# A change to a kernel

A Trainium2 kernel in raw Bass. Each change is traced through the code before it is run; then its result is given, and at the end why.

## The inputs

From the reference program:

~~~python
D_MODEL = 1024
BATCH = 1
SEQ = 256
DEPTH = 2
EPS = 1e-6
GRID_W = 64
D_MIX = D_MODEL
HEAD_DIM = 64
ATT_HEADS = (D_MIX // 2) // HEAD_DIM
ATT_KV_HEADS = 2
ATT_GROUP = ATT_HEADS // ATT_KV_HEADS
ATT_WIDTH = ATT_HEADS * HEAD_DIM
KV_WIDTH = ATT_KV_HEADS * HEAD_DIM
ATT_SCALE = HEAD_DIM ** -0.5
Q_BLOCK = 128
ROPE_THETA = 10000.0
ROPE_AXIS_DIM = HEAD_DIM // 2
HGRN_WIDTH = D_MIX // 4
HGRN_DK = 64
HGRN_DV = 64
HGRN_HEADS = HGRN_WIDTH // HGRN_DV
HGRN_CHUNK = 16
CONV_WIDTH = D_MIX - ATT_WIDTH - HGRN_WIDTH
CONV_KERNEL = 31
CONV_PAD = (CONV_KERNEL - 1) // 2
D_FF = 4 * D_MODEL
IN_COLS = ATT_WIDTH + 2 * KV_WIDTH + 5 * HGRN_WIDTH + 2 * CONV_WIDTH
N_A_LAYERS = DEPTH // 2
N_B_LAYERS = DEPTH - N_A_LAYERS
DN_ALPHA = (2.0 * DEPTH) ** 0.25
DN_BETA = (8.0 * DEPTH) ** -0.25
LN_EPS = 1e-5
HEAD_NORM_EPS = 1e-6
MIX_WIDTH = D_MODEL
MEM_LEN = 256
MEM_HEADS = 4
MEM_HEAD_DIM = D_MODEL // 16
MEM_WIDTH = MEM_HEADS * MEM_HEAD_DIM
GLA_HEADS = 4
GLA_GATE_RANK = 16
def setup_inputs(seed=0):
    out = dict(first_inputs(seed))
    for name, value in second_inputs(seed + 1).items():
        if name != "x":
            out[name + "_2"] = value
    return out
def setup_inputs(seed=0):
    import zlib
    import numpy as np
    out = dict(_drawn_inputs(seed))
    spreads = {}
    factors = {'q_norm': 5.952,
     'k_norm': 6.797,
     'conv_ln_b': 4.442,
     'a_b_gate_2': 8.0,
     'a_norm_g_2': 21.918}
    for name, (base, spread) in spreads.items():
        noise = np.random.default_rng([zlib.crc32(name.encode()), seed]).standard_normal(out[name].shape)
        drawn = base * np.exp(spread * noise) if base else spread * noise
        out[name] = jnp.asarray(drawn.astype(out[name].dtype))
    for name, factor in factors.items():
        out[name] = (out[name] * factor).astype(out[name].dtype)
    return out
~~~

## The kernel

This version passes the check below. Parts that the changes do not touch are left out, as marked.

~~~python
from contextlib import ExitStack
import numpy as np
import concourse.bass as bass
from concourse import mybir
F32 = mybir.dt.float32
BF16 = mybir.dt.bfloat16
F32R = mybir.dt.float32r
I32 = mybir.dt.int32
U32 = mybir.dt.uint32
ALU = mybir.AluOpType
ACT = mybir.ActivationFunctionType
AX = mybir.AxisListType
P = 128
TOK = 256
TT = TOK // P
D = 1024
KT = D // P
DEPTH = 2
# ... lines 19 to 32 left out
DN_ALPHA = (2.0 * DEPTH) ** 0.25
NEG = -1.0e30
KEYS = 128
PH = 8
TOPK = 16
FULL, NARROW = 4, 4
CANDS = FULL * TOPK + (TOPK - FULL) * NARROW
PAIRS = KEYS // 2
CHUNKS = 4
BC = KEYS // CHUNKS
# ... lines 43 to 48 stand in the diff
N_MIX2, N_WQ, N_DENSE, N_SHARED = [11, 10], 8, 2 * PAIRS, 6
N_SECOND = [m + N_OUT + N_WQ + N_DENSE for m in N_MIX2]
HP_FIRST = [N_MEM + l * N_FIRST for l in range(DEPTH)]
HP_SHARED = N_MEM + DEPTH * N_FIRST + N_SECOND[0]
HP_SECOND = [N_MEM + DEPTH * N_FIRST, HP_SHARED + N_SHARED]
HP_DENSE = [HP_SECOND[l] + N_MIX2[l] + N_OUT + N_WQ for l in range(DEPTH)]
N_HP = HP_SECOND[1] + N_SECOND[1]
def u_at(s):
    return s if s < AHEAD else 2 * s - 1
def v_at(s):
    return AHEAD + s if s < AHEAD - 1 else min(2 * s + 2, N_DENSE - 1)
CONST = {}
# ... lines 61 to 67 stand in the diff
PAR = {}
_c = 0
for _n, _w in (("norm_mix", 8), ("norm_mlp", 8), ("qg", 1), ("kg", 1), ("ng", 2), ("cw", 62), ("cb", 2),
               ("lng", 2), ("lnb", 2)):
    PAR[_n] = (_c, _c + _w)
    _c += _w
N_PAR = _c
class Steps:
    def __init__(self, eng, own):
        self.eng, self.own, self.count = eng, own, {}
    def mark(self, ins, s=None, n=1):
        s = self.own if s is None else s
        self.count[s.name] = self.count.get(s.name, 0) + n
        ins.then_inc(s, n)
        return self.count[s.name]
    def step(self, ins, s=None):
        s = self.own if s is None else s
        self.eng.wait_ge(s, self.mark(ins, s))
def build(nc, stream, x_in, mem_in, const_in, par_in, lb_in, par2_in, wg2_in, mask_in, rows_in, sk_in, out):
    ctx = ExitStack()
    with ctx:
        sems = {}
        def sem(name):
            if name not in sems:
                sems[name] = ctx.enter_context(nc.semaphore(name))
            return sems[name]
        cursor = [(nc.sbuf_base + 63) // 64 * 64]
        end = nc.sbuf_usable_end // 64 * 64
        def at(name, shape, dt=F32, off=None):
            size = int(np.prod(shape[1:])) * (2 if dt == BF16 else 4)
            o = cursor[0] if off is None else off
            if off is None:
                cursor[0] += (size + 63) // 64 * 64
            assert o + size <= end, (name, o + size, end)
            return nc.alloc_sbuf_tensor_at(name, list(shape), dt, offset=o)
# ... lines 103 to 108 left out
        CST = at("cst", [P, N_CONST])
        SMALL = at("small", [P, 112])
        X = at("x", [P, TT, D])
        mix0 = cursor[0]
        LBS = at("lbs", [P, 16], off=end - 64)
        PR = at("pr", [P, DEPTH, N_PAR], off=end - 64 - 704)
        LB = at("lb", [P, DEPTH, 2, 2, 2], off=end - 64 - 704 - 64)
        top = end - 64 - 704 - 64
# ... lines 117 to 119 left out
        MIXF = at("mixf", [P, KT, TOK], off=cursor[0] - 8192)
# ... lines 121 to 133 left out
        ST = [at("st0", [P, 2, NCH, HEAD]), at("st1", [P, 2, NCH, HEAD], off=mix0)]
# ... lines 135 to 140 left out
        XS = at("xs", [P, TT, D], off=r1)
        QK2 = at("qk2", [P, 5, TOK], off=r1)
        QK3 = at("qk3", [P, 5, TOK], off=r1 + 5 * TOK * 4)
        PM = at("pm", [P, 2, 2, TOK], off=r1)
        PT = at("pt", [P, 2, 2, TOK], off=r1 + 4096)
        KVM = at("kvm", [P, 1024], off=mix0)
        HH = at("hh", [P, 32, TOK], F32R, off=mix0)
        HL = at("hl", [P, 32, TOK], F32R, off=mix0 + 32768)
        RB = at("rb", [P, 2, 2 * TOK], off=mix0 + 65536)
# ... lines 150 to 152 left out
        def cst(name):
            a, b = CONST[name]
            return CST[:, a:b]
# ... lines 156 to 158 left out
        def flat(t):
            return t.rearrange("p a b -> p (a b)")
        def v16(t):
            return t.rearrange("p (a c) -> p a c", c=CHUNK)
        cursor[0] = mix0
# ... lines 164 to 170 left out
        GO2 = at("go2", [P, TT, 768], off=both)
        GSQ = at("gsq", [P, GLA_V], off=both + 6144)
# ... lines 173 to 177 left out
        KTD = at("ktd", [P, 4, TOK], off=cursor[0] - 4096)
        GO = at("go", [P, TT, 768], off=cursor[0] - 4096)
        RG = at("rg", [P, TT, 768], off=cursor[0] + 2048)
        B = at("b", [P, 4, TOK])
        KE = at("ke", [P, 4, TOK])
        SM = at("sm", [P, 4, TOK], off=cursor[0] - 4096)
# ... lines 184 to 190 left out
        assert cursor[0] <= end
        EXA = at("exa", [P, 4, TOK], off=both - 8192)
        EXB = at("exb", [P, 4, TOK], off=both - 4096)
# ... lines 194 to 201 left out
        assert cursor[0] <= end
        cursor[0] = mix0
        TFX = at("tfx", [P, 2, TT * PH, TOPK, TOPK], BF16, off=mix0)
        QP = at("qp", [P, 2 * PH, TOK])
        CD2 = at("cd2", [P, PH, CANDS], off=cursor[0])
        EQ = at("eq", [P, TT * PH, TOPK, TOPK], BF16, off=cursor[0] + 8192)
        SC = at("sc", [P, TT, 2 * PH, KEYS])
        S2 = at("s2", [P, TT, 2 * PH, KEYS], off=cursor[0])
        cd0 = cursor[0]
        CD = at("cd", [P, TT, PH, CANDS])
        BK = at("bk", [P, 4, TT * PH * TOPK], U32)
        BF = at("bf", [P, 4, TT * PH * TOPK])
        WIDE = at("wide", [P, TT * PH * TOPK])
        assert cursor[0] <= cd0 + 16384
        cursor[0] = cd0 + 16384
        TS = at("ts", [P, TT, 2 * PH, TOPK])
        TI = at("ti", [P, TT, 2 * PH, TOPK], U32)
        TF = at("tf", [P, TT, 2 * PH, TOPK])
        BS = at("bs", [P, TT * PH, TOPK])
        GX = at("gx", [P, TT * PH, TOPK])
        BJ = at("bj", [P, TT, PH, TOPK], U32)
        JF = at("jf", [P, 2, TT * PH, TOPK], BF16)
        GSUM = at("gsum", [P, TT * PH])
        SEL = at("sel", [P, 3, TT, PH * TOPK])
        SK = at("sk", [P, 2, KEYS])
        HA = at("ha", [P, AHEAD, 512])
        assert cursor[0] <= end
        x0 = mix0 - 8192
        PF = at("pf", [P, TOK], off=x0)
        PB = at("pb", [P, 2, TOK], BF16, off=x0 + 1024)
        EQB = at("eqb", [P, BC, TPS], BF16, off=x0 + 2048)
        OB = at("ob", [P, 3, BC, TPS], BF16, off=x0 + 3072)
        GS = at("gs", [P, 3, TOK], BF16, off=x0 + 6144)
        IOT = at("iot", [P, KEYS, TPS], BF16, off=cst0 + 4 * CONST["blk"][0])
        cursor[0] = mix0
        G = [at(f"g{i}", [P, BC, TOK]) for i in range(2)]
        g1 = mix0 + 4 * BC * TOK
        GA = at("ga", [P, AHEAD, 512], off=g1)
        OA2 = at("oa2", [P, KEYS, TPS], BF16, off=g1 + 16384)
        OB2 = at("ob2", [P, 3, BC, TPS], BF16, off=g1 + 16384 + 4096)
        GE = at("ge", [P, 2, 512])
        AH = [at(f"ah{i}", [P, 512], F32R) for i in range(2)]
        AL = [at(f"al{i}", [P, 512], F32R) for i in range(2)]
# ... lines 245 to 250 stand in the diff
        UC = [[M[0], M[1]], [PS[0], PS[1]]]
        mem_scr = nc.dram_tensor("mem_kv_scratch", [DEPTH, P, 1024], F32).ap()
        raw_loaded = [sem(f"raw_loaded{i}") for i in range(SLOTS)]
        bank_free = [sem(f"bank_free{i}") for i in range(4)]
        hi_ready, lo_ready, hp_used = sem("hi_ready"), sem("lo_ready"), sem("hp_used")
        read_out = [True] * N_HP
        for l in range(DEPTH):
            for i in range(N_DOWN - 4):
                read_out[HP_FIRST[l] + N_IN + N_OUT + N_UP + i] = False
# ... lines 260 to 263 left out
        def evicted(eng, i, it=0):
# ... lines 265 to 284 left out
        def attention_act(act, a, g0, heads, scale, dst, part, PM=PM, PT=PT, between=lambda n: None, panel=lambda n: None):
# ... lines 286 to 293 left out
            for n in range(heads):
# ... lines 295 to 299 left out
                for qt in range(2):
                    ins = act.activation(PM[:, g % 2, qt, :], M[g % 2][:, 256 * qt:256 * qt + 256], ACT.Exp,
                                         scale=scale, bias=SMALL[:, c + 2 + qt:c + 3 + qt], accum_out=SMALL[:, c + 4 + qt:c + 5 + qt])
# ... lines 303 to 311 left out
        def _(act):
            a = Steps(act, sem("act_step"))
            nxt = [0]
            def hi(i, it=0):
                act.wait_ge(raw_loaded[i % SLOTS], 16 * (i // SLOTS + 1) + it * 16)
                if i >= SLOTS:
                    act.wait_ge(hp_used, i + 1 - SLOTS + it * SLOTS)
# ... lines 319 to 338 left out
            def rms_rows(junk):
                for tt in range(TT):
                    a.step(act.activation(junk[:, tt, :], X[:, tt, :], ACT.Square, accum_out=SMALL[:, tt:tt + 1]))
                rstd(SMALL[:, 2:4], SMALL[:, 0:2], D, EPS, sem("row_rstd"))
# ... lines 343 to 352 left out
            for l in range(DEPTH):
# ... lines 354 to 356 left out
                for i in (2 * l, 2 * l + 1):
                    act.wait_ge(hp_used, i + 1)
# ... lines 359 to 363 left out
            for l in range(DEPTH):
                h0 = HP_FIRST[l]
# ... lines 366 to 370 left out
                act.wait_ge(hp_used, h0)
                xh_evict(1 + 2 * l, lambda k: par(l, "norm_mix", k))
                dst = [VR, Q, (E, 0), (E, 1), GT, AC, EG, None, (QK, 0), (QK, 2)]
                if l == 0:
                    act.wait_ge(sem("kvm_stored"), 16 * DEPTH)
                for u in range(N_IN):
                    hi_to(h0 + u + 4)
                    i = h0 + u
                    act.wait_ge(hp_used, i + 1)
# ... lines 380 to 399 left out
                for n in range(2 * CONV_K):
# ... lines 401 to 403 left out
                    a.mark(act.activation(DG[:, n % 4, :], cst("ident"), ACT.Copy, scale=par(l, "cw", n)), sem("diag_ready"))
# ... lines 405 to 435 left out
                with act.Fori(0, N_UP // 4) as it:
                    for u in range(4):
                        hi(h1 + u + 3, it)
                        act.wait_ge(hp_used, h1 + u + 1 + it * 4)
# ... lines 440 to 446 left out
            for l in range(DEPTH):
                s0 = HP_SECOND[l]
                act.wait_ge(sem("x_ready"), 2 * l + 1)
                act.wait_ge(hp_used, HP_SHARED if l > 0 else s0)
# ... lines 451 to 455 left out
                if l > 0:
                    for u in range(N_SHARED):
                        hi_to(HP_SHARED + u + 4)
                        i = HP_SHARED + u
                        act.wait_ge(hp_used, i + 1)
# ... lines 461 to 466 left out
                def mixing_panel(u):
                    hi_to(s0 + u + 4)
                    i = s0 + u
                    act.wait_ge(hp_used, i + 1)
# ... lines 471 to 506 left out
                if l == 0:
# ... lines 508 to 515 left out
                    for ch in range(4):
# ... lines 517 to 521 left out
                        for h in range(4):
                            c = 48 + 4 * (ch // 2) + h
                            ins = act.activation(GSQ[rows, :], GO[rows, ch // 2, GLA_V * h:GLA_V * h + GLA_V], ACT.Square, accum_out=SMALL[rows, c:c + 1])
                            a.step(ins)
                    rstd(SMALL[:, 48:56], SMALL[:, 48:56], GLA_V, EPS, sem("grs_ready"))
# ... lines 527 to 531 left out
                else:
# ... lines 533 to 539 left out
                    for n in range(2 * SLOT_H):
                        act.wait_ge(sem("dnb_ready"), n + 1)
                        c = 48 + 2 * (n % 2)
                        a.mark(act.activation(S3[:, n % 2, :], S3[:, n % 2, :], ACT.Exp, scale=KEYS ** -0.5, bias=SMALL[:, c:c + 1],
                                              accum_out=SMALL[:, c + 1:c + 2]), sem("dexp_ready"))
# ... lines 545 to 556 left out
                rstd(SMALL[:, 60:62], SMALL[:, 56:60].rearrange("p (t k) -> p t k", k=2)[:, :, 1], 1, LN_EPS, sem("ln_rstd"))
                def head_scores(h):
                    act.wait_ge(sem("keysc_done"), PH * l + h + 1)
                    a.mark(act.activation(SC[:, :, 2 * h:2 * h + 2, :], M[h % 4][:].rearrange("p (t s k) -> p t s k", t=TT, s=2), ACT.Copy), sem("keysc_ready"))
                act.wait_ge(sem("x_ready"), 2 * l + 2)
                act.dma_start(x_scr, X[:]).then_inc(sem("x_spilled"), 16)
# ... lines 563 to 565 left out
                for u in range(N_WQ):
                    hi_to(w0 + u + 4)
                    i = w0 + u
                    act.wait_ge(hp_used, i + 1)
# ... lines 570 to 572 left out
                head_scores(PH - 1)
                d0 = w0 + N_WQ
                for s in range(AHEAD):
                    hi_to(d0 + s + 4)
                    act.wait_ge(hp_used, d0 + s + 1)
                    act.activation(HA[:, s, :], PS[s % 2][:], ACT.Copy).then_inc(sem("ahead_copied"), 1)
                    if s >= AHEAD - 4:
                        side, tt = divmod(s - AHEAD + 4, 2)
                        act.wait_ge(sem("tf_ready"), l + 1)
                        a.mark(act.activation(TFX[:, side, PH * tt:PH * tt + PH, :, :],
                                              TF[:, tt].rearrange("p (h s) k -> p h s k", s=2)[:, :, side, :].unsqueeze(3).to_broadcast([P, PH, TOPK, TOPK]),
                                              ACT.Copy), sem("tfx_ready"))
                act.wait_ge(sem("gx_shifted"), l + 1)
                a.step(act.activation(flat(GX[:]), flat(GX[:]), ACT.Exp), sem("gx_ready"))
                act.wait_ge(sem("selt_done"), l + 1)
# ... lines 588 to 594 stand in the diff
                    act.activation(G[q % 2][:, :, bass.ds(it * (per * TPS) + TPS * k, TPS)].rearrange("p b t -> p t b"),
                                   PS[2 + k % 2][:].rearrange("p (t b) -> p t b", b=BC), ACT.Copy).then_inc(sem("table_ready"), 1)
                def gelu(s, it=0):
                    act.wait_ge(hp_used, d0 + u_at(s) + 1 + it * 4)
                    act.wait_ge(sem("al_ready"), s00 + s - 1 + it * 2)
                    act.activation(GE[:, s % 2, :], PS[s % 2][:], ACT.Gelu).then_inc(sem("ge_ready"), 1)
                def act_high(s, it=0):
                    act.wait_ge(sem("a_ready"), s00 + s + 1 + it * 2)
                    if s >= 2:
                        act.wait_ge(hp_used, d0 + v_at(s - 2) + 1 + it * 4)
                    act.activation(AH[s % 2][:], GA[:, s, :] if s < AHEAD else GE[:, s % 2, :], ACT.Copy).then_inc(sem("ah_ready"), 1)
                def dense_step(q, j, it=0):
                    s = STEPS * q + j
                    if s < AHEAD - 2:
                        hi(d0 + AHEAD + 3 + s)
                    elif s >= AHEAD - 1:
                        for n in (3, 4):
                            if 2 * s + n < N_DENSE:
                                hi(d0 + 2 * s + n, it)
                    if AHEAD <= s + 1 < PAIRS:
                        gelu(s + 1, it)
# ... lines 616 to 627 stand in the diff
                    table_copy(0, k)
                act_high(0)
                for j in range(AHEAD - 1):
                    dense_step(0, j)
                act.wait_ge(sem("al_ready"), s00 + AHEAD)
# ... lines 633 to 639 stand in the diff
                    with act.Fori(0, (STEPS - 1 - j0) // 2 - (q == 0)) as it:
                        for j in (j0, j0 + 1):
                            dense_step(q, j, it)
                    for j in range(STEPS - 3 if q == 0 else STEPS - 2, STEPS):
                        dense_step(q, j)
# ... lines 645 to 647 left out
                rstd(SMALL[:, 60:62], SMALL[:, 56:60].rearrange("p (t k) -> p t k", k=2)[:, :, 1], 1, LN_EPS, sem("ln_rstd"))
        def attention_dve(dve, v, g0, heads, scale, PM=PM, between=lambda n: None):
            def head_max(n):
# ... lines 651 to 653 left out
                v.step(dve.tensor_reduce(SMALL[:, c:c + 2], M[g % 2][:].rearrange("p (q k) -> p q k", q=2), AX.X, ALU.max))
                v.step(dve.tensor_scalar(SMALL[:, c + 2:c + 4], SMALL[:, c:c + 2], -scale, None, ALU.mult), sem("nb_ready"))
            def head_scale(n):
# ... lines 657 to 659 left out
                v.step(dve.reciprocal(SMALL[:, c + 6:c + 8], SMALL[:, c + 4:c + 6]))
                for qt in range(2):
                    ins = dve.tensor_scalar(PM[:, g % 2, qt, :], PM[:, g % 2, qt, :], SMALL[:, c + 6 + qt:c + 7 + qt], None, ALU.mult)
# ... lines 663 to 670 left out
        def _(dve):
            v = Steps(dve, sem("dve_step"))
# ... lines 673 to 691 left out
            def norm_rows(dst, inst):
                dve.wait_ge(sem("row_rstd"), inst)
                for tt in range(TT):
                    ins = dve.tensor_scalar(dst[:, tt, :], X[:, tt, :], SMALL[:, 2 + tt:3 + tt], None, ALU.mult)
                v.mark(ins, sem("rows_ready"))
            def residual(h):
                for u in range(4):
# ... lines 699 to 701 left out
                    dve.wait_ge(hp_used, i + 1)
                    xv = X[:, :, 256 * u:256 * u + 256]
                    dve.tensor_tensor(xv, xv, PS[i % 4][:].rearrange("p (t n) -> p t n", t=2), ALU.add).then_inc(bank_free[i % 4], 1)
# ... lines 705 to 711 left out
            v.step(dve.tensor_tensor(LBS[:, 8:12], LBS[:, 0:4], LBS[:, 4:8], ALU.add))
# ... lines 713 to 715 left out
            v.step(dve.tensor_tensor(LBS[:, 4:8], LBS[:, 4:8], LBS[:, 0:4], ALU.add))
            lb4 = [LB[:, l, :, :, 0].rearrange("p a b -> p a b") for l in range(DEPTH)]
            p4 = [LBS[:, 4 * l:4 * l + 4].rearrange("p (a b) -> p a b", b=2) for l in range(DEPTH)]
            for l in range(DEPTH):
# ... lines 720 to 725 left out
            for l in range(DEPTH):
                h0 = HP_FIRST[l]
# ... lines 728 to 756 left out
                def lag_sum(value):
                    count, here = value
                    dve.wait_ge(sem("dve_step"), count)
                    return v.mark(dve.tensor_tensor(v16(ACC[:])[:, :, here], v16(ACC[:])[:, :, here], v16(TB[:])[:, :, here], ALU.add))
                for n in range(2 * CHUNK):
# ... lines 762 to 774 left out
                    if n >= 2:
                        dve.wait_ge(sem("dve_step"), summed)
                    if n >= 1:
                        value = lag_value(n - 1)
                    dve.wait_ge(sem("dve_step"), decayed)
# ... lines 780 to 786 left out
                dve.wait_ge(sem("dve_step"), summed)
                lag_sum(value)
                dve.wait_ge(sem("diag_used"), 2 * CONV_K * (l + 1))
                for ct in range(2):
                    c = slice(256 * ct, 256 * ct + 256)
                    v.step(dve.tensor_scalar(AC[:, c], M[2][:, c], par(l, "cb", ct), None, ALU.add), sem("cy0_ready"))
# ... lines 793 to 813 left out
                for d in range(2):
                    first = 0 if d == 0 else NCH - 1
                    last = [v.mark(dve.memset(ST[d][:, :, first, :], 0.0))] * 2
                    dec = decays[d][:].rearrange("p (h n c) -> p h n c", h=2, c=CHUNK)[:, :, :, 0 if d == 0 else 15]
                    for n, tt in enumerate((0, 1) if d == 0 else (1, 0)):
                        dve.wait_ge(sem("u_done"), 8 * l + 4 * d + 2 * n + 2)
                        for c in range(8) if d == 0 else range(7, -1, -1):
                            ch = 8 * tt + c
                            to = ch + 1 if d == 0 else ch - 1
                            if 0 <= to < NCH:
                                for ht in range(2):
                                    dve.wait_ge(sem("dve_step"), last[ht])
# ... lines 826 to 828 left out
                    dve.wait_ge(sem("dve_step"), last[1])
                    v.step(dve.memset(SMALL[:, 41:42], 0.0), sem("state_ready"))
# ... lines 831 to 852 left out
                v.step(dve.tensor_tensor(flat(QK[:]), flat(QK[:]), flat(QK3[:]), ALU.add), sem("qk_ready"))
# ... lines 854 to 932 left out
            v.mark(dve.memset(SMALL[:, 43:44], 0.0), sem("x_ready"))
            for l in range(DEPTH):
# ... lines 935 to 937 left out
                if l == 0:
# ... lines 939 to 944 left out
                    v.step(dve.tensor_copy(flat(SM[:]).rearrange("p (n c) -> p n c", c=GLA_C), cst("gscan").unsqueeze(1).to_broadcast([P, 16, GLA_C])))
# ... lines 946 to 949 left out
                    v.step(dve.tensor_tensor(KE[k96].rearrange("p h (n c) -> p (h n) c", c=GLA_C),
                                             bc[:, :, GLA_C - 1].unsqueeze(2).to_broadcast([GLA_K, 16, GLA_C]), bc, ALU.subtract), sem("cum_ready"))
# ... lines 952 to 963 left out
                if l == 0:
# ... lines 965 to 989 left out
                    v.step(dve.tensor_tensor(go, go, SMALL[:, 48:56].unsqueeze(2).to_broadcast([P, 8, GLA_V]), ALU.mult), sem("gon_ready"))
                else:
                    dve.wait_ge(sem("mix_loaded1"), 48)
                    def slot_max(n):
# ... lines 994 to 1000 left out
                        v.step(dve.tensor_scalar(SMALL[:, c:c + 1], SMALL[:, 52:53], -KEYS ** -0.5, None, ALU.mult), sem("dnb_ready"))
                    def slot_sum(n):
# ... lines 1003 to 1010 left out
                        v.step(dve.tensor_scalar(o, S3[:, n % 2, 0:256], SMALL[:, 53:54], None, ALU.mult), sem("dsm_ready"))
# ... lines 1012 to 1030 left out
                dve.wait_ge(sem("dve_step"), v.count["dve_step"])
                v.step(dve.memset(SMALL[:, 46:47], 0.0), sem("mix2l_ready"))
                w0 = s0 + N_MIX2[l] + N_OUT
                lo_to(w0)
                for u in range(4):
# ... lines 1036 to 1038 left out
                    dve.wait_ge(hp_used, i + 1)
                    xv = X[:, :, 256 * u:256 * u + 256]
                    dve.scalar_tensor_tensor(out=xv, in0=xv, scalar=DN_ALPHA, in1=PS[i % 4][:].rearrange("p (t n) -> p t n", t=2),
                                             op0=ALU.mult, op1=ALU.add).then_inc(bank_free[i % 4], 1)
# ... lines 1043 to 1050 left out
                if l == 0:
                    v.step(dve.tensor_copy(IOT[:], cst("iota").unsqueeze(2).to_broadcast([P, KEYS, TPS])))
                for h in range(PH):
                    lo_to(min(w0 + h + 6, d0))
                    dve.wait_ge(sem("keysc_ready"), PH * l + h + 1)
# ... lines 1056 to 1059 left out
                for tt in range(TT):
                    two = TS[:, tt].rearrange("p (h s) k -> p h s k", s=2)
                    for a0, a1, b1, c0 in ((0, FULL, TOPK, 0), (FULL, TOPK, NARROW, FULL * TOPK)):
                        shape = [P, PH, a1 - a0, b1]
                        ins = dve.tensor_tensor(CD[:, tt, :, c0:c0 + (a1 - a0) * b1].rearrange("p h (i j) -> p h i j", j=b1),
                                                two[:, :, 0, a0:a1].unsqueeze(3).to_broadcast(shape),
                                                two[:, :, 1, 0:b1].unsqueeze(2).to_broadcast(shape), ALU.add)
                v.step(ins)
                for tt in range(TT):
                    best16(lambda g: CD[:, tt, g, :], lambda g: CD2[:, g, :], lambda g: BS[:, PH * tt + g, :], lambda g: BJ[:, tt, g, :], PH)
                v.step(dve.tensor_tensor(GX[:], BS[:], BS[:, :, 0:1].to_broadcast([P, TT * PH, TOPK]), ALU.subtract), sem("gx_shifted"))
                bj = BJ[:].rearrange("p a b c -> p (a b c)")
                for j, (n, op) in enumerate(((4, ALU.logical_shift_right), (TOPK - 1, ALU.bitwise_and), (2, ALU.logical_shift_right), (NARROW - 1, ALU.bitwise_and))):
                    ins = dve.tensor_scalar(BK[:, j, :], bj, n, None, op)
                v.step(ins)
                v.step(dve.tensor_copy(flat(BF[:]), flat(BK[:])))
                v.mark(dve.tensor_scalar(WIDE[:], BF[:, 2, :], FULL * TOPK / NARROW, None, ALU.is_ge))
                v.mark(dve.tensor_tensor(BF[:, 3, :], BF[:, 3, :], BF[:, 1, :], ALU.subtract))
                v.step(dve.scalar_tensor_tensor(out=BF[:, 2, :], in0=BF[:, 2, :], scalar=FULL * TOPK / NARROW - FULL, in1=BF[:, 0, :],
                                                op0=ALU.subtract, op1=ALU.subtract))
                v.step(dve.tensor_tensor(BF[:, 2:4, :], BF[:, 2:4, :], WIDE[:].unsqueeze(1).to_broadcast([P, 2, TT * PH * TOPK]), ALU.mult))
                v.step(dve.tensor_tensor(JF[:].rearrange("p s g k -> p s (g k)"), BF[:, 0:2, :], BF[:, 2:4, :], ALU.add))
                for side in range(2):
                    bc = [P, TT * PH, TOPK, TOPK]
                    v.step(dve.tensor_tensor(EQ[:], IOT[:, 0:TOPK, :].unsqueeze(1).to_broadcast(bc), JF[:, side].unsqueeze(2).to_broadcast(bc), ALU.is_equal))
                    dve.wait_ge(sem("tfx_ready"), 4 * l + 2 * side + 2)
                    v.step(dve.tensor_tensor(EQ[:], EQ[:], TFX[:, side], ALU.mult))
                    for n in (8, 4, 2):
                        v.step(dve.tensor_tensor(EQ[:, :, 0:n, :], EQ[:, :, 0:n, :], EQ[:, :, n:2 * n, :], ALU.add))
                    v.step(dve.tensor_tensor(SEL[:, side].rearrange("p t (h k) -> p (t h) k", k=TOPK), EQ[:, :, 0, :], EQ[:, :, 1, :], ALU.add))
                dve.wait_ge(sem("gx_ready"), l + 1)
                v.step(dve.tensor_reduce(GSUM[:], GX[:], AX.X, ALU.add))
# ... lines 1092 to 1097 stand in the diff
                    if c < 2:
                        v.step(dve.tensor_tensor(PF[:], PF[:], GS[:, c, :], ALU.subtract))
# ... lines 1100 to 1106 stand in the diff
                    if n > t0 + 1:
                        dve.wait_ge(sem("table_done"), (n - 1 if q == 0 else n) + it * per)
                    oa, ob = (OA2, OB2) if spare else (OA, OB)
                    t = bass.ds(it * (per * TPS) + TPS * k, TPS)
                    dve.tensor_tensor(EQB[:], IOT[:, BC * q:BC * q + BC, :], PB[:, 1, t].unsqueeze(1).to_broadcast([P, BC, TPS]),
                                      ALU.is_equal).then_inc(sem("eqb_ready"), 1)
                    dve.tensor_tensor(oa[:], IOT[:], PB[:, 0, t].unsqueeze(1).to_broadcast([P, KEYS, TPS]),
                                      ALU.is_equal).then_inc(sem("oa_ready"), 1)
                    dve.wait_ge(sem("eqb_ready"), n + 1 + it * per)
                    dve.tensor_tensor(ob[:], EQB[:].unsqueeze(1).to_broadcast([P, 3, BC, TPS]),
                                      GS[:, :, t].unsqueeze(2).to_broadcast([P, 3, BC, TPS]), ALU.mult).then_inc(sem("ob_ready"), 1)
# ... lines 1118 to 1125 stand in the diff
                    dve.wait_ge(sem("a_ready"), s00 + s + 1 + it * 2)
                    dve.tensor_tensor(AL[s % 2][:], ge, AH[s % 2][:].bitcast(F32), ALU.subtract).then_inc(sem("al_ready"), 1)
                def dense_step(q, j, it=0):
                    s = STEPS * q + j
                    if s < AHEAD - 2:
                        lo(d0 + AHEAD + 3 + s)
                    elif s >= AHEAD - 1:
                        for n in (3, 4):
                            if 2 * s + n < N_DENSE:
# ... lines 1135 to 1148 stand in the diff
                    one_hots(k // STEPS, k % STEPS)
                product(0, 0, 0)
                for j in range(AHEAD - 1):
                    dense_step(0, j)
                for q in range(CHUNKS):
                    j0 = AHEAD - 1 if q == 0 else 0
                    with dve.Fori(0, (STEPS - 1 - j0) // 2 - (q == 0)) as it:
                        for j in (j0, j0 + 1):
                            dense_step(q, j, it)
                    for j in range(STEPS - 3 if q == 0 else STEPS - 2, STEPS):
# ... lines 1159 to 1163 left out
                for tt in range(TT):
                    for n in range(2):
                        xv = X[:, tt, 512 * n:512 * n + 512]
                        ins = dve.scalar_tensor_tensor(out=xv, in0=xv, scalar=DN_ALPHA, in1=M[2 * tt + n][:], op0=ALU.mult, op1=ALU.add)
                        count = v.mark(ins)
                for tt in range(TT):
                    for n in range(2):
                        dve.wait_ge(sem("dve_step"), count - 3 + 2 * tt + n)
# ... lines 1172 to 1174 left out
            v.step(dve.memset(SMALL[:, 45:46], 0.0), sem("x_final"))
        @block.gpsimd
        def _(pool):
            p = Steps(pool, sem("pool_step"))
            pool.wait_ge(sem("cst_loaded"), 48)
            for l in range(DEPTH):
                h0 = HP_FIRST[l]
                evicted(pool, h0)
                pool.wait_ge(sem("t_done"), 4 * (2 * l + 2))
                for tt in range(TT):
                    for h in range(4):
# ... lines 1186 to 1197 stand in the diff
                ready()
                for kp in range(4):
                    for j in range(2):
                        for tt in range(TT):
                            k = 2 * kp + j
                            ins = pe.transpose(M[kp][:, 256 * j + P * tt:256 * j + P * tt + P], src[:, tt, P * k:P * k + P], cst("ident"))
                    ins.then_inc(sem("t_done"), 1)
            def three(out_, ah, al, bh, bl, first, last, **kw):
                pe.matmul(out_, ah, bh, start=first, stop=False, **kw)
                pe.matmul(out_, ah, bl, start=False, stop=False, **kw)
                return pe.matmul(out_, al, bh, start=False, stop=last, **kw)
# ... lines 1209 to 1212 left out
            def half(i, modes, it=0, hh=XH, hl=XL, k0=0, first=True, last=True, between=lambda c: None, inst=None):
# ... lines 1214 to 1219 left out
                if modes == "rr":
                    for tt in range(TT):
                        for k in range(KT):
                            operand(tt == 0, k)
                            ins = three(b[:, 256 * tt:256 * tt + 256], hh[:, k0 + k, P * tt:P * tt + P], hl[:, k0 + k, P * tt:P * tt + P],
                                        wh[:, k, :], wl[:, k, :], first and k == 0 and (last or tt == 0), last and k == KT - 1, skip_group_check=not (first and last))
# ... lines 1226 to 1239 left out
                ins.then_inc(hp_used, 1)
                between(1)
            def attention_pe(g0, heads, q, k, val, part, PM=PM, PT=PT, panel=lambda n: None):
# ... lines 1243 to 1252 left out
                for n in range(heads):
# ... lines 1254 to 1257 left out
                    for kt in range(2):
                        for qt in range(2):
                            ins = pe.transpose(M[2][:, 256 * kt + P * qt:256 * kt + P * qt + P], PM[:, g % 2, qt, P * kt:P * kt + P], cst("ident"))
# ... lines 1261 to 1275 left out
            for l in range(DEPTH):
                h0 = HP_FIRST[l]
# ... lines 1278 to 1342 left out
                def over_heads(ready, lhs, done):
                    pe.wait_ge(sem(ready), l + 1)
                    for j in range(3):
                        n = 512 if j < 2 else 256
                        pe.matmul(M[1 + j][:, 0:n], cst(lhs), flat(QK2[:])[:, 512 * j:512 * j + n], start=True, stop=True).then_inc(sem(done), 1)
# ... lines 1348 to 1362 left out
                pe.matmul(PS[2][:], cst("blk"), XX[:, 0, :], start=True, stop=True).then_inc(sem("hss_done"), 1)
# ... lines 1364 to 1380 left out
            for l in range(DEPTH):
# ... lines 1382 to 1411 left out
                if l == 0:
# ... lines 1413 to 1450 left out
                    for kt in range(6):
                        for tt in range(TT):
                            c = 256 * (kt % 2) + P * tt
                            ins = pe.transpose(M[kt // 2][:, c:c + P], GO2[:, tt, P * kt:P * kt + P], cst("ident"))
                    ins.then_inc(sem("got_done"), 1)
                else:
# ... lines 1457 to 1467 left out
                    for sl in range(SLOT_H):
# ... lines 1469 to 1474 left out
                        for kt in range(2):
                            for qt in range(2):
                                ins = pe.transpose(M[2][:, 256 * kt + P * qt:256 * kt + P * qt + P], PD[:, sl % 2, qt, P * kt:P * kt + P], cst("ident"))
# ... lines 1478 to 1493 left out
                def head_scores(h):
                    evicted(pe, w0 + h)
                    if h >= 4:
                        pe.wait_ge(sem("keysc_ready"), PH * l + h - 3)
# ... lines 1498 to 1501 left out
                    ins.then_inc(sem("keysc_done"), 1)
                pe.wait_ge(sem("keys_loaded"), 16 * (l + 1))
                for u in range(N_WQ):
                    half(w0 + u, "cc", inst=6 + 2 * l if u == 0 else None)
                    if u >= 1:
# ... lines 1507 to 1513 stand in the diff
                    if 2 <= s < AHEAD:
                        pe.wait_ge(sem("ahead_copied"), AHEAD * l + s - 1)
                    elif s >= AHEAD:
                        pe.wait_ge(sem("ge_ready"), s00 + s - 1 + it * 2)
                    wh, wl = (t[i % SLOTS][:].rearrange("p (k n) -> p k n", k=KT) for t in (HI, LO))
# ... lines 1519 to 1522 left out
                    ins.then_inc(hp_used, 1)
# ... lines 1524 to 1527 left out
                for c in range(3):
                    for tt in range(TT):
                        ins = pe.transpose(M[c // 2][:, 256 * (c % 2) + P * tt:256 * (c % 2) + P * tt + P], SEL[:, c, tt, :], cst("ident"))
                ins.then_inc(sem("selt_done"), 1)
                pe.wait_ge(sem("pf_ready"), l + 1)
                for n in range(4):
                    for j in range(4):
                        pe.matmul(M[n][:, P * j:P * j + P], cst("zero"), cst("zero"), start=(j == 0), stop=False, skip_group_check=True)
                def table(q, k, it=0, per=2):
                    n = t0 + STEPS * q + k
                    pe.wait_ge(sem("oa_ready"), n + 1 + it * per)
                    pe.wait_ge(sem("ob_ready"), n + 1 + it * per)
                    if n >= 2:
                        pe.wait_ge(sem("table_ready"), n - 1 + it * per)
                    oa, ob = (OA2, OB2) if q == 0 and k % 2 == 0 else (OA, OB)
                    for t in range(TPS):
                        for c in range(3):
                            ins = pe.matmul(PS[2 + k % 2][:, BC * t:BC * t + BC], oa[:, :, t], ob[:, c, :, t], start=(c == 0), stop=(c == 2))
                    ins.then_inc(sem("table_done"), 1)
                def expert_out(s, it=0):
                    i = d0 + v_at(s)
                    pe.wait_ge(lo_ready, i + 1 + it * 4)
                    pe.wait_ge(sem("al_ready"), s00 + s + 1 + it * 2)
# ... lines 1551 to 1556 left out
                                ins = three(M[2 * tt + n][:], AH[s % 2][:, m], AL[s % 2][:, m], vh[:, bi, c], vl[:, bi, c], False, False, skip_group_check=True)
                    ins.then_inc(hp_used, 1)
                def dense_step(q, j, it=0):
                    s = STEPS * q + j
                    if AHEAD <= s + 1 < PAIRS:
                        expert_in(s + 1, it)
# ... lines 1563 to 1570 stand in the diff
                for k in range(STEPS):
                    table(0, k)
                for j in range(AHEAD - 1):
                    dense_step(0, j)
                for q in range(CHUNKS):
                    j0 = AHEAD - 1 if q == 0 else 0
                    with pe.Fori(0, (STEPS - 1 - j0) // 2 - (q == 0)) as it:
                        for j in (j0, j0 + 1):
                            dense_step(q, j, it)
                    for j in range(STEPS - 3 if q == 0 else STEPS - 2, STEPS):
                        dense_step(q, j)
                for n in range(4):
                    ins = pe.matmul(M[n][:, 0:P], cst("zero"), cst("zero"), start=False, stop=True, skip_group_check=True)
# ... lines 1584 to 1587 left out
def _constants():
    c = np.zeros((P, N_CONST), np.float32)
    i = np.arange(P)
    def put(name, v):
        a, b = CONST[name]
        c[:, a:b] = v
    put("ident", np.eye(P))
    put("iota", i[None, :])
    put("blk", (i[:, None] // HEAD) == (i[None, :] // HEAD))
    put("ones", 1.0)
# ... lines 1598 to 1603 left out
    put("rot", rot)
    tok = np.arange(TOK)
    inv = (np.float32(10000.0) ** (-np.arange(0, 32, 2, dtype=np.float32) / np.float32(32)))
    pos = np.where(((i % 64) // 32 == 0)[:, None], (tok // 64)[None, :], (tok % 64)[None, :]).astype(np.float32)
    ang = pos * inv[i % 16][:, None]
    put("cos", np.cos(ang))
    put("sin", np.sin(ang))
    put("chunkmask", (i[:, None] // CHUNK) == np.arange(8)[None, :])
    j = np.arange(16)
# ... lines 1613 to 1618 stand in the diff
    sizes = [512, 128, 128, 256, 256, 256, 256, 256, 256, 256]
    at = np.concatenate([[0], np.cumsum(sizes)])
    qa, ka, va, qh, ih, ff, fb, gh, ac, gc = [np.arange(at[n], at[n + 1]) for n in range(10)]
    heads = qa.reshape(8, HEAD)
    q = np.concatenate([heads[[c, c + 4]].reshape(-1) for c in range(4)])
    return np.concatenate([ih, qh, ff, fb, gh, ac, gc, ka, va, q])
def _order_out():
    heads = np.arange(512).reshape(8, HEAD)
    return np.concatenate([heads[[c, c + 4]].reshape(-1) for c in range(4)] + [np.arange(512, 1024)])
def _columns(v):
    return v.reshape(v.shape[0], -1, P).transpose(0, 2, 1)
def layout_first(inp):
# ... lines 1631 to 1633 left out
    for l in range(DEPTH):
        parts.append(_half_panels(wm[l]))
    oi, oo = _order_in(), _order_out()
    for l in range(DEPTH):
# ... lines 1638 to 1642 left out
    par = np.concatenate([
# ... lines 1644 to 1646 left out
        f("conv_w").reshape(DEPTH, CONV_K, 2, P).transpose(0, 3, 2, 1).reshape(DEPTH, P, 62),
        _columns(f("conv_b")), _columns(f("conv_ln_g")), _columns(f("conv_ln_b"))], axis=2)
    lb = np.stack([f("hgrn_lb_fwd"), f("hgrn_lb_bwd")], 1).reshape(DEPTH, 2, 2, P).transpose(3, 0, 1, 2).reshape(P, 8)
    lb = np.concatenate([lb, np.zeros((P, 8), np.float32)], 1)
    return parts, par, lb
def layout_second(inp):
    f = lambda n: np.asarray(inp[n])
    parts = []
    qk = np.arange(GLA_H * GLA_K).reshape(GLA_H, GLA_K)
    wa = f("a_w_in_2")[0]
    n_qk, n_v = GLA_H * GLA_K, GLA_H * GLA_V
    gate0 = 2 * n_qk + 2 * n_v
    pad = np.zeros((D, 2 * GLA_H, P), np.float32)
    pad[:, :, :GLA_K] = wa[:, :2 * n_qk].reshape(D, 2 * GLA_H, GLA_K)
    pad[:, 0, GLA_K:GLA_K + 16] = wa[:, gate0:gate0 + 16]
    a_in = np.concatenate([pad.reshape(D, -1), wa[:, gate0 + 16:], wa[:, 2 * n_qk:gate0]], axis=1)
    wb, n_q = f("b_w_in_2")[0], GROUPS * SLOT_H * P
    b_in = np.concatenate([wb[:, n_q:], wb[:, :n_q].reshape(D, GROUPS, SLOT_H, P).transpose(0, 2, 1, 3).reshape(D, n_q)], axis=1)
    for l, w_in in enumerate([a_in, b_in]):
# ... lines 1666 to 1670 left out
        u = f("peer_u_2")[l].reshape(KEYS, PAIRS, 2, KT, P).transpose(1, 4, 3, 2, 0).reshape(PAIRS, P, HP)
        v = f("peer_v_2")[l].reshape(KEYS, PAIRS, 2, D).transpose(1, 0, 2, 3).reshape(PAIRS, P, HP)
        dense = np.empty((2 * PAIRS, P, HP), np.float32)
        for s in range(PAIRS):
# ... lines 1675 to 1679 left out
    rows = np.stack([np.stack([f(f"ln_{n}_g_2")[l], f(f"ln_{n}_b_2")[l]]) for l in range(DEPTH) for n in ("mix", "ffn")])
    keys = np.ascontiguousarray(f("peer_sub_keys_2").transpose(0, 3, 1, 2))
    return parts, par2, np.ascontiguousarray(f("a_w_gate2_2")[0]), rows, keys
def _dilated_mask():
    i, j = np.arange(TOK)[:, None], np.arange(TOK)[None, :]
# ... lines 1685 to 1687 left out
def kernel(**inputs):
# ... lines 1689 to 1697 left out
    aps = {k: nc.dram_tensor(k, v.shape, F32, kind="ExternalInput").ap() for k, v in arrays.items()}
    out = nc.dram_tensor("out", (TOK, D), F32, kind="ExternalOutput").ap()
# ... lines 1700 to 1703 left out
~~~

## The check

Each version is built for the chip and then run in the instruction-level simulator with its race detector on. The run must end, and the outputs must be finite and agree with the reference within bounds. A version can fail by a data race, a semaphore race, a deadlock, NaN or inf, wrong values, a read of memory that it has not written, or a refusal by the build. The simulator fills memory that was never written with NaN and refuses most reads of bytes that still belong to an earlier tile.

## Change 1, to the kernel above

~~~diff
--- before.py
+++ after.py
@@ -43,6 +43,9 @@
 STEPS = PAIRS // CHUNKS
 AHEAD = 8
 TPS = TOK // STEPS
+BUILT = 2
+TABS = BUILT * STEPS
+N_SEL = PH * TOPK
 N_MEM = 2 * DEPTH
 N_IN, N_OUT, N_UP, N_DOWN = 10, 4, 16, 16
 N_FIRST = N_IN + N_OUT + N_UP + N_DOWN
@@ -61,7 +64,7 @@
 _c = 0
 for _n, _w in (("ident", 128), ("iota", 128), ("zero", 128), ("blk", 128), ("ones", 128), ("rot", 128),
                ("cos", 256), ("sin", 256), ("chunkmask", 8), ("notfirst", 16), ("first", 16),
-               ("notlast", 16), ("last", 16), ("gscan", 64), ("causal", 64)):
+               ("notlast", 16), ("last", 16), ("gscan", 64), ("causal", 64), ("tokid", 2)):
     CONST[_n] = (_c, _c + _w)
     _c += _w
 N_CONST = _c
@@ -245,6 +248,10 @@
         OA = at("oa", [P, KEYS, TPS], BF16)
         assert cursor[0] <= end
         x_scr = nc.dram_tensor("x_scratch", [P, TT, D], F32).ap()
+        ZT = at("zt", [P, 512], off=end - 3584)
+        IDX = at("idx", [P, TT, N_SEL], U32, off=end - 1600)
+        GATE = [at("gate0", [P, N_SEL], off=end - 576), at("gate1", [P, N_SEL], off=mix0 - 512)]
+        tab = [nc.dram_tensor(f"gate_table{l}", [KEYS, KEYS * TOK], F32).ap() for l in range(DEPTH)]
         PS = [ctx.enter_context(nc.psum_tensor(f"lin{i}", [P, 512], F32)) for i in range(4)]
         M = [ctx.enter_context(nc.psum_tensor(f"m{i}", [P, 512], F32)) for i in range(4)]
         UB = [PS[0:4], [M[1], M[2], M[3], PS[0]]]
@@ -588,7 +595,7 @@
                 act.wait_ge(sem("x_spilled"), 16 * (l + 1))
                 a.mark(act.activation(flat(PB[:]), M[0][:], ACT.Copy))
                 a.step(act.activation(PF[:], M[1][:, 0:256], ACT.Copy), sem("pf_ready"))
-                t0, s00 = (CHUNKS * STEPS) * l, PAIRS * l
+                t0, s00 = TABS * l, PAIRS * l
                 def table_copy(q, k, it=0, per=2):
                     n = t0 + STEPS * q + k
                     act.wait_ge(sem("table_done"), n + 1 + it * per)
@@ -616,12 +623,11 @@
                     two = q == 0 and AHEAD - 1 <= j < STEPS - 1
                     if two:
                         table_copy(1, 2 * (j - AHEAD + 1), it, 4)
-                    elif 0 < q < CHUNKS - 1:
-                        table_copy(q + 1, j, it)
                     if s + 1 < PAIRS:
                         act_high(s + 1, it)
                     if two:
                         table_copy(1, 2 * (j - AHEAD + 1) + 1, it, 4)
+                act.wait_ge(sem("idx_ready"), l + 1)
                 for s in range(AHEAD):
                     a.mark(act.activation(GA[:, s, :], HA[:, s, :], ACT.Gelu), sem("ge_ready"))
                 for k in range(STEPS):
@@ -633,7 +639,7 @@
                 for q in range(CHUNKS):
                     j0 = AHEAD - 1 if q == 0 else 0
                     if q == CHUNKS - 1:
-                        act.wait_ge(sem("table_done"), t0 + CHUNKS * STEPS)
+                        act.wait_ge(sem("table_done"), t0 + TABS)
                         act.wait_ge(sem("al_ready"), s00 + STEPS * q)
                         act.dma_start(X[:], x_scr).then_inc(sem("x_back"), 16)
                         act.dma_start(ROWS[:], rows_in[2 * l + 1].partition_broadcast(P)).then_inc(sem("x_back"), 16)
@@ -1092,6 +1098,17 @@
                 v.step(dve.reciprocal(GSUM[:], GSUM[:]))
                 v.step(dve.tensor_tensor(SEL[:, 2].rearrange("p t (h k) -> p (t h) k", k=TOPK), GX[:],
                                          GSUM[:].unsqueeze(2).to_broadcast([P, TT * PH, TOPK]), ALU.mult), sem("sel_ready"))
+                v.step(dve.scalar_tensor_tensor(out=BF[:, 0, :], in0=flat(SEL[:, 0]), scalar=float(KEYS), in1=flat(SEL[:, 1]), op0=ALU.mult, op1=ALU.add))
+                dve.wait_ge(sem("x_spilled"), 16 * (l + 1))
+                if l == 0:
+                    dve.wait_ge(sem("table_zeroed"), 16 * DEPTH)
+                else:
+                    dve.wait_ge(sem("scattered"), 16 * TT * N_SEL * l)
+                for tt in range(TT):
+                    v.mark(dve.tensor_copy(GATE[tt][:], SEL[:, 2, tt]))
+                    v.mark(dve.tensor_scalar(IDX[:, tt, :], BF[:, 0, N_SEL * tt:N_SEL * tt + N_SEL], float(TOK), cst("tokid")[:, tt:tt + 1], ALU.mult, ALU.add))
+                dve.wait_ge(sem("dve_step"), v.count["dve_step"])
+                v.step(dve.memset(SMALL[:, 47:48], 0.0), sem("idx_ready"))
                 dve.wait_ge(sem("pf_ready"), l + 1)
                 for c in range(3):
                     v.step(dve.tensor_copy(GS[:, c, :], PF[:]))
@@ -1100,7 +1117,7 @@
                 dve.wait_ge(lo_ready, d0 + AHEAD)
                 nxt[0] = d0 + AHEAD
                 lo_to(d0 + AHEAD + 3)
-                t0, s00 = (CHUNKS * STEPS) * l, PAIRS * l
+                t0, s00 = TABS * l, PAIRS * l
                 def one_hots(q, k, it=0, per=2):
                     n = t0 + STEPS * q + k
                     spare = q == 0 and k % 2 == 0
@@ -1118,8 +1135,10 @@
                     dve.wait_ge(sem("ob_ready"), n + 1 + it * per)
                 def product(s, q, k, it=0):
                     dve.wait_ge(sem("ge_ready"), s00 + s + 1 + it * 2)
-                    if isinstance(it, int):
+                    if isinstance(it, int) and q < BUILT:
                         dve.wait_ge(sem("table_ready"), t0 + STEPS * (q + 1))
+                    elif isinstance(it, int):
+                        dve.wait_ge(sem(f"g{q}_loaded"), 16 * (l + 1))
                     ge = GA[:, s, :] if s < AHEAD else GE[:, s % 2, :]
                     dve.tensor_tensor(ge, ge, flat(G[q % 2][:, bass.ds(it * 4 + 2 * k, 2), :]), ALU.mult).then_inc(sem("a_ready"), 1)
                     dve.wait_ge(sem("ah_ready"), s00 + s + 1 + it * 2)
@@ -1135,14 +1154,10 @@
                                 lo(d0 + 2 * s + n, it)
                     if s + 1 < PAIRS:
                         product(s + 1, q + (j + 1) // STEPS, (j + 1) % STEPS, it)
-                    if q == 0:
-                        if AHEAD - 1 <= j < STEPS - 1:
-                            for k in (2 * (j - AHEAD + 1) + 1, 2 * (j - AHEAD + 1) + 2):
-                                one_hots(1 + k // STEPS, k % STEPS, it, 4)
-                    else:
-                        nq = q + 1 + (j + 1) // STEPS
-                        if nq < CHUNKS:
-                            one_hots(nq, (j + 1) % STEPS, it)
+                    if q == 0 and AHEAD - 1 <= j < STEPS - 1:
+                        for k in (2 * (j - AHEAD + 1) + 1, 2 * (j - AHEAD + 1) + 2):
+                            if k < STEPS:
+                                one_hots(1, k, it, 4)
                 for k in range(STEPS + 1):
                     if k == 1:
                         dve.wait_ge(sem("ge_ready"), s00 + AHEAD)
@@ -1186,12 +1201,32 @@
                         ins = pool.tensor_tensor(VX[:, tt, h, :, :], VR[:, tt, 64 * h:64 * h + 64].unsqueeze(1).to_broadcast([P, 8, HEAD]),
                                                  cst("chunkmask").unsqueeze(2).to_broadcast([P, 8, HEAD]), ALU.mult)
                 p.mark(ins, sem("vx_ready"))
+                if l == 0:
+                    p.step(pool.memset(ZT[:], 0.0))
+                pool.wait_ge(hp_used, h0 + N_IN)
+                rep = KEYS * TOK // 512
+                pool.dma_start(tab[l].rearrange("a (r c) -> a r c", c=512), ZT[:].unsqueeze(1).to_broadcast([P, rep, 512])).then_inc(sem("table_zeroed"), 16)
             for l in range(DEPTH):
                 d0 = HP_DENSE[l]
                 pool.wait_ge(lo_ready, d0)
                 for i in range(d0, d0 + AHEAD):
                     pool.wait_ge(hi_ready, i + 1)
                     pool.tensor_tensor(LO[i % SLOTS][:], RAW[:, i % SLOTS, :], HI[i % SLOTS][:].bitcast(F32), ALU.subtract).then_inc(lo_ready, 1)
+                pool.wait_ge(sem("table_zeroed"), 16 * DEPTH)
+                pool.wait_ge(sem("idx_ready"), l + 1)
+                n0 = TT * N_SEL * l
+                for h in range(PH):
+                    if h > 0:
+                        pool.wait_ge(sem("scattered"), 16 * (n0 + TT * TOPK * h))
+                    for tt in range(TT):
+                        for c in range(TOPK * h, TOPK * h + TOPK):
+                            pool.indirect_dma_start(out=tab[l].rearrange("a (c o) -> (a c) o", o=1),
+                                                    out_offset=bass.IndirectOffsetOnAxis(ap=IDX[:, tt, c:c + 1], axis=0),
+                                                    in_=GATE[tt][:, c:c + 1], in_offset=None, compute_op=ALU.add).then_inc(sem("scattered"), 16)
+                pool.wait_ge(sem("scattered"), 16 * (n0 + TT * N_SEL))
+                for q in range(BUILT, CHUNKS):
+                    pool.wait_ge(sem("al_ready"), PAIRS * l + STEPS * (q - 1))
+                    pool.dma_start(flat(G[q % 2][:]), tab[l][:, BC * TOK * q:BC * TOK * q + BC * TOK]).then_inc(sem(f"g{q}_loaded"), 16)
         @block.tensor
         def _(pe):
             def transposes(inst, src, ready):
@@ -1507,7 +1542,7 @@
                         head_scores(u - 1)
                 head_scores(PH - 1)
                 d0 = w0 + N_WQ
-                t0, s00 = (CHUNKS * STEPS) * l, PAIRS * l
+                t0, s00 = TABS * l, PAIRS * l
                 def expert_in(s, it=0):
                     i = d0 + u_at(s)
                     pe.wait_ge(lo_ready, i + 1 + it * 4)
@@ -1563,8 +1598,6 @@
                     two = q == 0 and AHEAD - 1 <= j < STEPS - 1
                     if two:
                         table(1, 2 * (j - AHEAD + 1), it, 4)
-                    elif 0 < q < CHUNKS - 1:
-                        table(q + 1, j, it)
                     expert_out(s, it)
                     if two:
                         table(1, 2 * (j - AHEAD + 1) + 1, it, 4)
@@ -1613,6 +1646,7 @@
     for name, v in (("first", j == 0), ("notfirst", j > 0), ("last", j == 15), ("notlast", j < 15)):
         put(name, v)
     put("gscan", (np.arange(64) > 0))
+    put("tokid", i[:, None] + P * np.arange(TT)[None, :])
     put("causal", (i % 64)[:, None] <= np.arange(64)[None, :])
     return c
 def _order_in():
~~~

### Trace

1. The hunks in order.
 - Constants: BUILT=2, TABS=32, N_SEL=128; CST gains `tokid` (2 columns).
 - Memory: ZT at end-3584, IDX at end-1600, GATE0 at end-576, GATE1 at mix0-512, and two DRAM tables of 128 x 32768 floats.
 - ACT: `t0 = TABS * l`, no table copies for chunks 2 and 3, a wait on `idx_ready`, and `table_done` at t0+32.
 - DVE: computes indices and gates; `product` waits on `g{q}_loaded` for q>=2; one-hots stop at 32.
 - Pool: zeroes the tables, issues 256 accumulating scatters per layer, and loads G for chunks 2 and 3.
 - PE: the same t0, and no `table(q + 1, j, it)`.
 - Host: fills `tokid`.

2. Constants. The earlier columns sum to 1480, so tokid is 1480..1481. Does IOT overwrite it? IOT starts at column 384 and takes 128\*16\*2 = 4096 bytes, which is 1024 columns, so it ends at 1408. tokid survives. CST grows from 5920 to 5928 bytes and both round to 5952, so mix0 does not move.

3. New SBUF tensors against each other.
 - ZT spans end-3584..end-1536, IDX end-1600..end-576, GATE0 end-576..end-64. LBS begins at end-64.
 - ZT and IDX share 64 bytes. DVE writes IDX in layer 0 after `dve.wait_ge(sem("table_zeroed"), 16 * DEPTH)`, the full count of both zeroing DMAs, so the ZT reads are over.
 - IDX and GATE0 lie over PR and LB, which the printed lines read only in the first part.
 - GATE1 is x0+7680..8192. PF, PB, EQB, OB and GS end at 1024, 2048, 3072, 6144 and 7680, so it is the free tail of X. DVE waits for `x_spilled` first.

4. The dense tenants. From mix0: two G of 32768, then GE, AH, AL and OA of 4096 each, giving mix0+81920. HA ends at mix0+49152+10304+3072+1024+16384 = mix0+79936. IDX must clear OA, since scatters run while chunks 0 and 1 are built; ZT must clear HA, since HA is written without a wait on `table_zeroed`. The lines fixing mix0 against end are left out, so no total can be formed. ZT against the unseen mixing tensors is also undecided. If OA reaches ZT, DVE's `table_zeroed` wait precedes the OA write.

5. Is the index exact? SEL0\*128+SEL1 is at most 16383; times 256 plus a token of at most 255 gives 4194303, below 2^24, so the fp32 Vector arithmetic is exact. The DRAM row is SEL0 and the column SEL1\*256+token. The matmul form has `oa` from PB[:,0] as the row and `EQB` from PB[:,1] as the chunk column, so G[a, b, t] agrees. The slice `BC * TOK * q` selects 8192 columns, the size of flat(G).

6. Overlays on DVE's operands. BF lies at mix0+44032..48128 and GA at mix0+32768..49152, so GA's first write would destroy BF before IDX is computed. The new `act.wait_ge(sem("idx_ready"), l + 1)` precedes the GA loop. DVE waits for its own count before the memset that signals idx_ready, so IDX and both gates have landed. SMALL column 47 has no other printed user.

7. Scatter collisions. One DMA writes 128 elements, one per token, so indices are unique within it. The 32 DMAs of a head cover two token halves and 16 distinct candidate pairs, so they meet no common element. Two heads may pick the same pair for a token; the Trainium skill's DMA page warns that an accumulate loses another write landing between its read and its write. Before head h, the code waits for `16 * (n0 + TT * TOPK * h)`: for h=1 in layer 0 that is 512, exactly all 32 issued DMAs; h=7 gives 3584; layer 1, h=1 gives 4608. Each is the full total issued, so no later increment can meet it. Zeroing precedes through `table_zeroed` at 32.

8. Are the table counts right after the removal? Chunk 0 one-hots are k=0..15, plus chunk 1 k=0 in the prologue. At j=7, it=0 come k=1,2; at j=8, k=3,4; it=2 reaches k=12. Static j=13 gives 13,14 and j=14 gives 15, with 16 dropped by `if k < STEPS`. That is 32. PE and ACT do 2\*(j-7) and the next for j=7..14, again 16. In layer 1, t0=32 matches, and `table(0,0)` waits for table_ready 31.

9. Removed waits. Chunk 2 product(32) is issued statically at q=1, j=15, with `it` an int, so it waits for g2_loaded >= 16(l+1). Product(48) does the same for g3. In-loop products stay within a chunk already awaited.

10. G reuse. Pool loads chunk 2 into G[0] at al_ready s00+16. DVE increments al_ready after waiting `a_ready` for s=15, so all chunk 0 reads are done. Chunk 3 into G[1] waits for s00+32, past GA, OA2 and chunk 1. The wait for all 256 scatters orders the DRAM read.

11. Does a cycle exist? Pool finishes its eight LO panels before waiting for idx_ready. ACT signals `pf_ready` before its idx_ready wait; DVE signals idx_ready before waiting for pf_ready. idx_ready needs `x_spilled`, started earlier, and in layer 1 4096 on scattered, reached in layer 0. g2 needs 16 products, which use only the matmul tables. No cycle appears.

12. X reload. ACT now waits for table_done t0+32 and al_ready s00+48. Products 32..47 follow g2_loaded, which follows every scatter, so GATE1 is no longer read. OB is finished too. IDX in layer 1 waits for 4096.

13. Operand legality. Accumulating and indirect DMAs are on GpSimd, as the skill requires. The zero source repeats with step 0, allowed for a source; the destination names each element once. It is 128\*64 = 8192 runs of 2 KiB; the skill warns of too many descriptors for the Pool carveout but gives no number that decides this.

14. Weighing. No printed line shows a certain fault. The riskiest access is the accumulate of one head over another's element, closed by `pool.wait_ge(sem("scattered"), 16 * (n0 + TT * TOPK * h))`. What remains is ZT or IDX over unseen tenants, and the Pool descriptor limit of step 13. The expectation is a pass.

Verdict before the run: it passes the check (chance of passing: 73 in 100).

### Result

The version passed the check. It also gave the right result on a Trainium2 chip.

## Why change 1 passed

A near version failed with a data race:

~~~text
RaceCondition: Single-core race (core 0)
WRITE(idx_174) without proper synchronization with prior op READ(zt_173) that updates table_zeroed to 32, but this WRITE only waited on table_zeroed >= 16. The prior op is SDMA packets on SWDGE queue 0 (qPoolDynamic) engines 0,1,2,3,4,5,6,7,8,9,10,11,12,13,14,15 (#1 on engine 0).
Prior Instruction I-7148 :  PL DMACopy wait:S[hp_used]>=60 out=[dt.float32@gate_table1_set:[[512, 8192], [1, 1], [1, 512]]] in=[dt.float32@zt_173_set:[[512, 128], [0, 64], [1, 512]]] queue=qPoolDynamic mode=Copy oob_is_err=True cce_op=AluOpType.bypass single_packet=False ant_dge_precooked=False  update:S[table_zeroed]+=16
[cut]
~~~

From that version to this one:

~~~diff
--- before.py
+++ after.py
@@ -1101,5 +1101,7 @@
                 v.step(dve.scalar_tensor_tensor(out=BF[:, 0, :], in0=flat(SEL[:, 0]), scalar=float(KEYS), in1=flat(SEL[:, 1]), op0=ALU.mult, op1=ALU.add))
                 dve.wait_ge(sem("x_spilled"), 16 * (l + 1))
-                if l > 0:
+                if l == 0:
+                    dve.wait_ge(sem("table_zeroed"), 16 * DEPTH)
+                else:
                     dve.wait_ge(sem("scattered"), 16 * TT * N_SEL * l)
                 for tt in range(TT):
@@ -1137,5 +1139,5 @@
                         dve.wait_ge(sem("table_ready"), t0 + STEPS * (q + 1))
                     elif isinstance(it, int):
-                        dve.wait_ge(sem("g_loaded"), 16 * ((CHUNKS - BUILT) * l + q - BUILT + 1))
+                        dve.wait_ge(sem(f"g{q}_loaded"), 16 * (l + 1))
                     ge = GA[:, s, :] if s < AHEAD else GE[:, s % 2, :]
                     dve.tensor_tensor(ge, ge, flat(G[q % 2][:, bass.ds(it * 4 + 2 * k, 2), :]), ALU.mult).then_inc(sem("a_ready"), 1)
@@ -1157,6 +1159,4 @@
                             if k < STEPS:
                                 one_hots(1, k, it, 4)
-                if l == 0:
-                    dve.wait_ge(sem("table_zeroed"), 16 * DEPTH)
                 for k in range(STEPS + 1):
                     if k == 1:
@@ -1227,5 +1227,5 @@
                 for q in range(BUILT, CHUNKS):
                     pool.wait_ge(sem("al_ready"), PAIRS * l + STEPS * (q - 1))
-                    pool.dma_start(flat(G[q % 2][:]), tab[l][:, BC * TOK * q:BC * TOK * q + BC * TOK]).then_inc(sem("g_loaded"), 16)
+                    pool.dma_start(flat(G[q % 2][:]), tab[l][:, BC * TOK * q:BC * TOK * q + BC * TOK]).then_inc(sem(f"g{q}_loaded"), 16)
         @block.tensor
         def _(pe):
~~~

ZT starts at `end - 3584` and holds 2048 bytes, so it ends at `end - 1536`. IDX starts at `end - 1600`. The two share 64 bytes. The Pool engine zeroes both tables by DMAs that read ZT, and DVE later writes IDX over its tail.

In layer 0 the line `dve.wait_ge(sem("table_zeroed"), 16 * DEPTH)` stands before the IDX writes. It asks for 32, the total of both DMAs, so both have finished reading.

The near version had that wait later, just before `for k in range(STEPS + 1):`, after IDX was written. Its message names this pair: WRITE(idx_174) against READ(zt_173) by the DMA into gate_table1, which waits `hp_used` >= 60. That is layer 1's zeroing, since HP_FIRST[1] + N_IN = 50 + 10. The write was ordered only with `table_zeroed` >= 16; no printed line shows where that 16 comes from.

The deciding rule comes from the message: the write must be ordered after the reader's update to 32. The Trainium skill's DMA page agrees that only the full increment shows a DMA's completion. In layer 1, DVE waits on `scattered` instead. Layer 0's wait has by then covered both ZT reads.

This version passed the check and gave the right result on the chip. The near version on a chip: not run.

The trace in hindsight. Step 3 decided it: it found the 64 shared bytes and the wait for 32 that orders them, although step 14 named the accumulating scatters as the riskiest access.

Step 6 is false in "GA's first write would destroy BF": GA[:, 0, :] covers mix0+32768..34816, while BF begins at mix0+44032. The write for s=5, at 43008..45056, is the first to reach it. The `idx_ready` wait precedes all eight writes, so the conclusion stands.

Steps 3 and 4 left ZT and IDX against unseen tenants open because of left-out lines. Step 13 left the Pool descriptor limit open. The simulator pass shows no conflict there in that run, and the chip result shows that the 8192-run zeroing DMAs complete on the chip.

To carry over. When a new buffer's bytes overlap the source of earlier DMAs, check that the first write to the new buffer is ordered, by the writing engine's own wait or through a chain of waits as in step 12, after the full total of every DMA still reading those bytes.
